# A change to a kernel

A Trainium2 kernel in raw Bass. Each change is traced through the code before it is run; then its result is given, and at the end why.

## The inputs

From the reference program:

~~~python
D_MODEL = 1024
BATCH = 1
SEQ = 1024
DEPTH = 2
N_EVEN = (DEPTH + 1) // 2
N_ODD = DEPTH // 2
LRU_WIDTH = 512
LRU_BLOCKS = 8
LRU_BLOCK = LRU_WIDTH // LRU_BLOCKS
LRU_CONV = 4
LRU_C = 8.0
MLA_HEADS = 8
Q_LORA = 256
KV_LORA = 128
QK_NOPE = 64
QK_ROPE = 32
V_HEAD = 64
ROPE_THETA = 10000.0
Q_BLOCK = 128
EVEN_IN = 2 * LRU_WIDTH + Q_LORA + KV_LORA + QK_ROPE
EVEN_MIX = LRU_WIDTH + MLA_HEADS * V_HEAD
M_HEADS = 4
M_QK = 128
M_V = 256
M_CHUNK = 64
GATE_CAP = 15.0
ODD_IN = 2 * M_HEADS * M_QK + 2 * M_HEADS * M_V + 2 * M_HEADS
ODD_MIX = M_HEADS * M_V
D_FF = 2816
FFN_CONV = 3
EPS = 1e-6
kernel_name = "hybrid_rglru_mla_mlstm_convffn"
~~~

The reference program's inputs, by name, type and shape:

~~~text
x: float32 [1, 1024, 1024]
positions: int32 [1, 1024]
e_norm_g: float32 [1, 1024]
e_w_in: float32 [1, 1024, 1440]
e_lru_conv_w: float32 [1, 4, 512]
e_lru_conv_b: float32 [1, 512]
e_lru_w_a: float32 [1, 8, 64, 64]
e_lru_b_a: float32 [1, 8, 64]
e_lru_w_x: float32 [1, 8, 64, 64]
e_lru_b_x: float32 [1, 8, 64]
e_lru_lambda: float32 [1, 512]
e_q_norm_g: float32 [1, 256]
e_w_qb: float32 [1, 256, 768]
e_kv_norm_g: float32 [1, 128]
e_w_kvb: float32 [1, 128, 1024]
e_w_out: float32 [1, 1024, 1024]
o_norm_g: float32 [1, 1024]
o_w_in: float32 [1, 1024, 3080]
o_b_igate: float32 [1, 4]
o_b_fgate: float32 [1, 4]
o_out_norm_g: float32 [1, 1024]
o_w_out: float32 [1, 1024, 1024]
f_norm_g: float32 [2, 1024]
f_w_up: float32 [2, 1024, 5632]
f_conv_w: float32 [2, 3, 5632]
f_conv_b: float32 [2, 5632]
f_w_down: float32 [2, 2816, 1024]
final_norm_g: float32 [1024]
~~~

## The kernel

This version passes the check below. Parts that the changes do not touch are left out, as marked.

~~~python
from contextlib import ExitStack
import numpy as np
import concourse.bass as bass
from concourse import mybir
ALU = mybir.AluOpType
ACT = mybir.ActivationFunctionType
F32 = mybir.dt.float32
F32R = mybir.dt.float32r
I32 = mybir.dt.int32
AX_X = mybir.AxisListType.X
P = 128
D = 1024
# ... lines 13 to 31 left out
RING = 4
STAGE = 2
# ... lines 34 to 69 left out
        self.eng, self.sem, self.n, self.shift = eng, sem, 0, 0
# ... lines 71 to 86 left out
def build(nc, wt, xt, pos, par, con, wqb, wkvb, wlru, wg, spill, out):
    with ExitStack() as ctx:
# ... lines 89 to 91 left out
        def sem(name):
            if name not in sems:
                sems[name] = ctx.enter_context(nc.semaphore(name))
            return sems[name]
# ... lines 96 to 192 left out
        gaT = at("gaT", m1 + 10 * KB + 768, [P, P])
        gAT = at("gAT", m1 + 11 * KB + 256, [P, P])
        gMT = at("gMT", m1 + 11 * KB + 768, [P, P])
        wgs = at("wgs", q1 + 20 * KB, [P, KT * P])
        wghi = at("wghi", q1 + 24 * KB, [P, KT * P], F32R)
        wglo = at("wglo", q1 + 28 * KB, [P, KT * P], F32R)
        grow = xnf[0:8, 1, :]
        junk = at("junk", m1 + 12 * KB + 768, [P, MV])
        gz, gt, gsp, ga, gnb = (ginfo[:, a:b] for a, b in ((0, 64), (64, 128), (128, 160), (160, 192), (192, 224)))
        gex = ginfo[:, 224:256]
        m_row, m_next, ml_row = ginfo[0:1, 256:288], ginfo[0:1, 260:292], ginfo[0:1, 292:324]
        g_exp = ginfo[:, 384:512]
        g_row = ginfo[0:1, 512:576]
        g_last = ginfo[0:32, 576:577]
        g_mcol = ginfo[0:32, 577:578]
        msw = at("msw", nw, [P, 2, MH * P])
        mkw = at("mkw", nw + 4 * KB, [P, 2, MH * P])
        mnum = at("mnum", nw + 8 * KB, [P, MH, MVA])
        mtx = at("mtx", nw + 12 * KB + 256, [P, MH * P])
        mtmp = at("mtmp", nw + 14 * KB + 256, [P, MVA])
        mhn = at("mhn", nw + 15 * KB + 512, [P, MH, MV])
        identr = at("identr", nw + 19 * KB + 512, [P, P], F32R)
        masksr = at("masksr", 104 * KB + C_MASKQ * 4, [P, P], F32R)
        assert nw + 19 * KB + 512 + P * 4 <= sh
        ident = cons[:, C_ID:C_ID + P]
        ones = cons[:, C_ONE:C_ONE + P]
        tri = cons[:, C_TRI:C_TRI + P]
        maskq = cons[:, C_MASKQ:C_MASKQ + P]
        masks = cons[:, C_MASKS:C_MASKS + P]
        std, rstd = small[:, 0:8], small[:, 8:16]
        eps = small[:, 16:17]
        lcoef, lexp = small[:, 20:24], small[:, 80:84]
        l0, l1, l2, l3 = small[:, 24:28], small[:, 28:32], small[:, 32:36], small[:, 36:40]
        nmax, rsum, rinv = small[:, 40:42], small[:, 84:88], small[:, 44:46]
        mss, mden, mrd, mt2, msd, mrs, msc = (small[:, 48 + 4 * n:52 + 4 * n] for n in range(7))
# ... lines 228 to 233 stand in the diff
        def groups_of(qt):
            return [(a, min(4, qt + 1 - a)) for a in range(0, qt + 1, 4)]
        def pcol(name, i, n=1):
            return pars[:, _cols[name] + i:_cols[name] + i + n]
        ps = psum("ps", [P, 8, HALF])
        halves = [slice(s * HALF, (s + 1) * HALF) for s in range(2)]
        w_landed = [sem(f"w_landed{n}") for n in range(STAGE)]
        w_hi, w_ready, w_used = sem("w_hi"), sem("w_ready"), sem("w_used")
        x_in = [sem(f"x_in{k}") for k in range(KT)]
        x_second = [sem(f"x_second{k}") for k in range(KT)]
        half_done = sem("half_done")
        def block_hi(q):
            return whi[:, 2 + q % 4 // 2, q % 2 * HALF:(q % 2 + 1) * HALF]
        def block_lo(q):
            return wlo[:, 2 + q % 4 // 2, q % 2 * HALF:(q % 2 + 1) * HALF]
        stage_free = [sem(f"stage_free{n}") for n in range(STAGE)]
        block = ctx.enter_context(nc.Block())
        @block.sync
        def _(sp):
            sp.dma_start(pars[:], par).then_inc(sem("pars_in"), 16)
            def load(t, n, round_):
                if n is not None:
                    sp.wait_ge(w_ready, n)
                sp.dma_start(stage[:, round_, :], wt[bass.ds(t * P, P), :]).then_inc(w_landed[round_], 16)
            load(0, None, 0)
            for s in range(2):
                for k in range(KT):
                    sp.dma_start(hT[:, k, halves[s]], xt[k * P:(k + 1) * P, halves[s]]
                                 ).then_inc((x_in, x_second)[s][k], 16)
                    if s == 0 and k == 1:
                        load(1, None, 1)
                    if s == 0 and k == KT - 1:
                        load(2, 1, 0)
                    if s == 1 and k == KT - 1:
                        load(3, 2, 1)
# ... lines 269 to 271 left out
            def tile_loads(first, last):
                with sp.Fori(first // STAGE, last // STAGE) as i:
# ... lines 274 to 338 left out
                pool.wait_ge(sem("norm_acc"), acc_count(name, k - 1, s))
            squares, sums, _ = scratch(name)
            nc.gpsimd.tensor_tensor(sums[:, halves[s]], (squares[:, 0, :] if k == 1 else sums)[:, halves[s]],
                                    squares[:, k % 2, halves[s]], ALU.add).then_inc(sem("norm_acc"), 1)
        @block.gpsimd
        def _(pool):
            def split(r, landed, hi_count, used):
                slot, st = r % RING, r % STAGE
                pool.wait_ge(w_landed[st], landed)
                if used is not None:
                    pool.wait_ge(w_used, used)
                nc.gpsimd.tensor_tensor(whi[:, slot, :], stage[:, st, :], one_col.to_broadcast([P, 1024]),
                                        ALU.mult).then_inc(w_hi, 1)
                rest(r, hi_count)
            def rest(r, hi_count):
                slot, st = r % RING, r % STAGE
                pool.wait_ge(w_hi, hi_count)
                nc.gpsimd.tensor_tensor(wlo[:, slot, :], stage[:, st, :], whi[:, slot, :].bitcast(F32),
                                        ALU.subtract).then_inc(w_ready, 1)
            pool.wait_ge(w_ready, RING)
            def first_tiles(i, hold=None):
                for r in range(RING):
                    if hold is not None and r == RING - 1:
                        pool.wait_ge(*hold)
                    split(r, (i * (RING // STAGE) + r // STAGE + 1) * 16, i * RING + r + 1, (i - 1) * RING + r + 1)
            def lru_rest(j, hi_count):
                pool.wait_ge(sem("act_hi"), hi_count)
                nc.gpsimd.tensor_tensor(alo[:, j, :], ylru[:, j, :], ahi[:, j, :].bitcast(F32),
                                        ALU.subtract).then_inc(sem("lru_split"), 1)
            def head_part(h, part):
                if part < 2:
                    return qf[part][0:QK, :], q_hi[h % 2][0:QK, halves[part]], q_lo[h % 2][0:QK, halves[part]]
                tok = halves[part - 2]
                return kf[0:QK, tok], k_hi[h % 2][0:QK, tok], k_lo[h % 2][0:QK, tok]
            def head_lo(h, part, count):
                src, hi, lo = head_part(h, part)
# ... lines 375 to 389 stand in the diff
            def weight_rest(h):
                pool.wait_ge(sem("wh_in"), 2 * h)
                nc.gpsimd.tensor_tensor(wh_lo[:, h % 2, :].rearrange("p (n c) -> p n c", n=2),
                                        wqb_s[:, :, h * P:(h + 1) * P],
                                        wh_hi[:, h % 2, :].rearrange("p (n c) -> p n c", n=2).bitcast(F32),
                                        ALU.subtract).then_inc(sem("wh_rest"), 1)
            weight_rest(1)
            for n, j in enumerate((0, 1)):
                lru_rest(j, n + 3)
            pool.wait_ge(w_ready, T_L0_OUT + 1)
# ... lines 400 to 409 stand in the diff
                split(t, (t // STAGE + 1) * 16, t + 1, t - RING + 1)
            first_tiles(T_FFN0 // RING - 1)
            first_tiles(T_FFN0 // RING, (sem("norm_ready"), 2 * KT * (wide_before("F0n") + 1)))
            for i in range(T_FFN0 // RING + 1, (T_FFN0 + PLAIN) // RING):
                first_tiles(i)
            def stage_half(r, n):
                return stage[:, r, n * HALF:(n + 1) * HALF]
            def block_rest(L, q, c, src):
                pool.wait_ge(sem(L + "b_hi"), q + 1)
                nc.gpsimd.tensor_tensor(block_lo(c), src, block_hi(c).bitcast(F32), ALU.subtract
                                        ).then_inc(sem(L + "b_ready"), 1)
            def up_blocks(L, sg, sv, landed, i, q, c):
                a11, a12, a21, a22 = stage_half(sg, 0), stage_half(sg, 1), stage_half(sv, 0), stage_half(sv, 1)
                pool.wait_ge(w_landed[sg], landed)
                block_rest(L, q, c, a11)
                pool.wait_ge(w_landed[sv], landed)
                nc.gpsimd.tensor_tensor(s3_tmp[:, :], a11, a21, ALU.subtract).then_inc(sem(L + "b_sum"), 1)
                pool.wait_ge(sem(L + "b_sum"), i * 4 + 1)
                nc.gpsimd.tensor_tensor(a21, a21, a22, ALU.add).then_inc(sem(L + "b_sum"), 1)
                pool.wait_ge(sem(L + "b_sum"), i * 4 + 2)
                pool.wait_ge(sem(L + "b_ready"), q + 1)
                nc.gpsimd.tensor_tensor(a11, a21, a11, ALU.subtract).then_inc(sem(L + "b_sum"), 1)
                pool.wait_ge(sem(L + "b_sum"), i * 4 + 3)
                block_rest(L, q + 1, c + 1, a11)
                block_rest(L, q + 2, c + 2, s3_tmp[:, :])
                block_rest(L, q + 3, c + 3, a21)
                block_rest(L, q + 4, c + 4, a12)
                block_rest(L, q + 5, c + 5, a22)
                pool.wait_ge(sem(L + "b_ready"), q + 6)
                pool.sem_inc(stage_free[sv], 1)
                nc.gpsimd.tensor_tensor(a12, a12, a11, ALU.subtract).then_inc(sem(L + "b_sum"), 1)
                pool.wait_ge(sem(L + "b_sum"), i * 4 + 4)
                block_rest(L, q + 6, c + 6, a12)
                pool.wait_ge(sem(L + "b_ready"), q + 7)
                pool.sem_inc(stage_free[sg], 1)
# ... lines 445 to 478 left out
            def second_tiles(i, hold=None):
                for r in range(RING):
                    if hold is not None and r == RING - 1:
# ... lines 482 to 497 left out
        def pe_sums(pe, name, s, squares):
            bank = norm_banks[name][s]
            def add(src, first, last):
                for c in range(4):
                    mm = nc.tensor.matmul(ps[:, bank, c:c + 1], src[:, (4 * s + c) * P:(4 * s + c + 1) * P], one_col,
                                          start=first and c == 0, stop=last, skip_group_check=True)
# ... lines 504 to 596 left out
        def product3(bank, wcols, slot, rhs_k, k_first, k_last, tok):
            hi, lo = whi[:, slot, wcols], wlo[:, slot, wcols]
# ... lines 599 to 601 left out
        def m_tile(pe, t, slot, banks, evac=None, xn=None):
            pe.wait_ge(w_ready, t + 1)
            for s in range(2):
                if evac is not None:
                    evac(s)
                for k in range(KT):
                    if xn is not None:
                        xn(k, s)
                    mm = product3(ps[:, banks[s], :], slice(k * P, (k + 1) * P), slot,
# ... lines 611 to 753 left out
        def act_mlp(act, ch, L, t0, layer):
# ... lines 755 to 782 left out
            def silu_half(f, s, conv=None):
                act.wait_ge(sem(L + "conv"), f * 4 + (1 + s if conv is None else conv))
# ... lines 785 to 793 left out
            def block(q, c, src, sums=None, landed=None):
                if sums is not None:
                    act.wait_ge(b_sum, sums)
                if landed is not None:
# ... lines 798 to 941 left out
        def dve_mlp(dve, ch, L, t0, layer, next_norm):
# ... lines 943 to 957 left out
            def half_prod(f, s, bank, conv=None):
                dve.wait_ge(sem(L + "silu"), f * 2 + (1 + s))
                dve.wait_ge(sem(L + "conv"), f * 4 + (3 + s if conv is None else conv))
# ... lines 961 to 977 left out
            def piece_lo(name, k, n, hi, out=None):
                dve.wait_ge(sem("t_hi"), t_count(L, name, k))
                dve.wait_ge(sem("t_sum"), t_base(L) + 4 * k + 4)
                nc.vector.tensor_tensor(rpieces[place(k, n)][:, :] if out is None else out, pieces[place(k, n)][:, :],
# ... lines 982 to 1012 left out
            def add(g, n, done, last=False):
                m, s = (n % KT, n // KT) if last else (n // 2, n % 2)
                dve.wait_ge(*done)
                h = hT[:, m, halves[s]]
                if last:
                    bank = LAST_BANKS[n % 4]
                else:
                    bank = 4 + n % (4 if isinstance(g, int) and g == 0 else 3)
                nc.vector.tensor_tensor(h, h, ps[:, bank, :], ALU.add).then_inc(sem(L + "added"), 1)
            def up1(g, i, q, last=False):
# ... lines 1023 to 1028 left out
                if not last:
# ... lines 1030 to 1112 left out
            up1(g, i, q, last=True)
# ... lines 1114 to 1119 left out
            def last_add(n):
                add(g, n, (sem(L + "down"), (g - 1) * (2 * KT - 2) + (2 * KT - 1 + n + 1)) if n < 2 * KT - 1
                    else (b_used, BLOCKS), last=True)
# ... lines 1123 to 1181 left out
        def _(pe):
# ... lines 1183 to 1219 left out
                                         xc[:, s * HALF:(s + 1) * HALF], start=True, stop=True
                                         ).then_inc(sem("lru_pre"), 1)
            pe.wait_ge(sem("const_in"), 16)
            raw_tiles()
            m_tile(pe, 3, 3 % RING, (0, 1), lambda s: pe.wait_ge(sem("xr_out"), s + 1))
            lru_gates(0)
            for j in range(2, LRU_T):
                m_tile(pe, 2 * j, 2 * j % RING, (2, 3),
                       lambda s: pe.wait_ge(sem("gt_out"), 1) if j == 2 else pe.wait_ge(sem("xr_out"), 2 * j + s - 1))
                lru_gates(j - 1)
                m_tile(pe, 2 * j + 1, (2 * j + 1) % RING, (0, 1), lambda s: pe.wait_ge(sem("gt_out"), j))
            t = 2 * LRU_T
            m_tile(pe, t, t % RING, (2, 3), lambda s: pe.wait_ge(sem("xr_out"), 2 * LRU_T + s - 1))
            lru_gates(LRU_T - 1)
            m_tile(pe, t + 1, (t + 1) % RING, (0, 1), lambda s: pe.wait_ge(sem("gt_out"), LRU_T))
            for s in range(2):
                pe_sums(pe, "nk", s, sqb)
            pe.wait_ge(sem("lru_r"), LRU_T)
            m_tile(pe, t + 2, (t + 2) % RING, (4, 5))
            for s in range(2):
                pe_spread(pe, "nk", s, diagb)
            pe.wait_ge(sem("lru_i"), LRU_T)
            def latent_sums(s):
                if s == 1:
                    pe.wait_ge(sem("lat_in"), 3)
                    for half in range(2):
                        pe_sums(pe, "nq", half, sqb)
            m_tile(pe, t + 3, (t + 3) % RING, (6, 7), latent_sums)
            for s in range(2):
                pe_spread(pe, "nq", s, diagb)
            wv = wkvb_s[:, :].rearrange("p (h e) -> p h e", h=HEADS)[:, :, NOPE:NOPE + VH]
            def values(c):
                if c >= 2:
                    pe.wait_ge(sem("v_read"), c - 1)
                nc.tensor.matmul(ps[:, 0 + c % 2, :], lat[:, 2, c * P:(c + 1) * P], wv,
# ... lines 1255 to 1268 stand in the diff
                    for k in range(2):
                        wc = slice(k * P, (k + 1) * P)
                        nc.tensor.matmul(ps[:, bank, :], wh_hi[:, par, wc], lat_hi[:, k, tok], start=(k == 0), stop=False)
                        nc.tensor.matmul(ps[:, bank, :], wh_hi[:, par, wc], lat_lo[:, k, tok], start=False, stop=False)
                        mm = nc.tensor.matmul(ps[:, bank, :], wh_lo[:, par, wc], lat_hi[:, k, tok], start=False,
                                              stop=(k == 1))
                else:
                    mm = nc.tensor.matmul(ps[0:NOPE, bank, :], wk[:, par, :], lat[:, 2, tok], start=True, stop=True)
                mm.then_inc(sem("proj"), 1)
            def project_first(part, bank):
                tok = halves[part % 2]
                if part < 2:
                    for k in range(2):
                        mm = nc.tensor.matmul(ps[:, bank, :], wqb_s[:, k, 0:P], lat[:, k, tok], start=(k == 0),
                                              stop=(k == 1))
                else:
                    mm = nc.tensor.matmul(ps[0:NOPE, bank, :], wkvb_s[:, 0:NOPE], lat[:, 2, tok], start=True, stop=True)
                mm.then_inc(sem("proj"), 1)
# ... lines 1287 to 1293 stand in the diff
                n = (qt + 1) * P
                rows = slice(qt * P, (qt + 1) * P)
                hi, lo = q_hi[par][0:QK, rows], q_lo[par][0:QK, rows]
                for a in range(0, n, HALF):
                    w = min(HALF, n - a)
                    bank = ps[:, b + a // HALF, 0:w]
                    nc.tensor.matmul(bank, hi, k_hi[par][0:QK, a:a + w], start=True, stop=False)
                    nc.tensor.matmul(bank, hi, k_lo[par][0:QK, a:a + w], start=False, stop=False)
                    mm = nc.tensor.matmul(bank, lo, k_hi[par][0:QK, a:a + w], start=False, stop=True)
                mm.then_inc(sem("scores"), 1)
            def transpose(k, step, grp):
                pe.wait_ge(sem("probs"), step + 2)
                for n, (a, w) in enumerate(groups_of(order[k])):
                    pe.wait_ge(sem("pt_read"), grp + n + 1)
                    for kb in range(a, a + w):
                        mm = nc.tensor.transpose(ps[:, 5 + (group_parity[k] + n) % 2, (kb - a) * P:(kb - a + 1) * P],
                                                 pbuf[:, k % 2, kb * P:(kb + 1) * P], ident)
                    mm.then_inc(sem("pt"), 1)
            def weigh(h, k, step, grp):
                pe.wait_ge(sem("o_read"), step + 1)
                qt = order[k]
                o = ps[:, 7, 0:VH]
                for n, (a, w) in enumerate(groups_of(qt)):
                    pe.wait_ge(sem("pt_read"), grp + n + 3)
                    for kb in range(a, a + w):
                        mm = nc.tensor.matmul(o, ptb[:, k % 2, kb * P:(kb + 1) * P],
                                              vtok[:, kb, bass.ds(h * VH, VH)], start=(kb == 0), stop=(kb == qt),
                                              skip_group_check=True)
                mm.then_inc(sem("o"), 1)
            def turn(p, n, last):
                _, first, blocks = turns[n]
                done = max(order.index(b) for b in range(first, first + blocks))
                pe.wait_ge(sem("o_read"), (p * 16 + (8 + done + 1)) + 1)
                if n == 0:
# ... lines 1328 to 1333 stand in the diff
            def head_pair(p, last=False):
                for i in range(16):
                    par, k = i // 8, i % 8
                    step = p * 16 + i
                    grp = p * 24 + (12 * par + groups_before[k])
                    transpose(k, step, grp)
                    j = i + 2
                    if not (last and j >= 16):
# ... lines 1342 to 1349 stand in the diff
                            turn(p, n, last)
            pe.wait_ge(sem("wb_in"), 32)
            pe.wait_ge(sem("kv_normed"), 1)
            for part in (2, 3):
                project_first(part, first_banks[part])
            for c in range(2):
                values(c)
            pe.wait_ge(sem("dve_lat"), 4)
            project_first(1, first_banks[1])
            for c in range(2, 4):
                values(c)
            pe.wait_ge(sem("kpe_ready"), 1)
            project_first(0, first_banks[0])
            for c in range(4, TT):
                values(c)
            pe.wait_ge(sem("v_read"), TT)
            for i in range(2):
                scores(0, 0, i, i)
            with pe.Fori(0, HEADS // 2 - 1) as p:
                head_pair(p)
            head_pair(HEADS // 2 - 1, last=True)
            pe.wait_ge(sem("lru_split"), 2)
            pe.wait_ge(sem("y_read"), len(turns) * (HEADS // 2 - 1) + 1)
            def last_pair_turned(k, s):
                if k == KT - 1 and s == 0:
                    pe.wait_ge(sem("y_read"), len(turns) * (HEADS // 2) + 1)
            def sums_within(k, s):
                if k == 2 and s == 1:
                    pe_sums(pe, "F0n", 0, sqf)
                if k == 6 and s == 1:
                    pe_spread(pe, "F0n", 0, diagf)
            for m in range(KT):
                m_tile(pe, T_L0_OUT + m, (T_L0_OUT + m) % RING, (2 * (1 - m % 2), 2 * (1 - m % 2) + 1),
                       lambda s: pe.wait_ge(sem("L0res"), 2 * m + s + 1),
                       last_pair_turned if m == 0 else sums_within if m == KT - 1 else None)
            pe_mlp(pe, "F0", T_FFN0, "n1")
# ... lines 1386 to 1432 left out
            with pe.Fori(0, 2) as n:
                for j in range(4):
                    slot = slot_of(T_L1_V + j)
                    pe.wait_ge(w_ready, n * 4 + (T_L1_V + j + 1))
                    for c in range(TT):
# ... lines 1438 to 1441 left out
                        for kk in range(2):
# ... lines 1443 to 1445 left out
                            nc.tensor.matmul(ps[:, c, :], ahi[:, k, tok], whi[:, slot, cols], start=(k == 0),
                                             stop=False)
                            nc.tensor.matmul(ps[:, c, :], alo[:, k, tok], whi[:, slot, cols], start=False,
                                             stop=False)
                            mm = nc.tensor.matmul(ps[:, c, :], ahi[:, k, tok], wlo[:, slot, cols], start=False,
# ... lines 1451 to 1563 left out
        def _(act):
# ... lines 1565 to 1628 left out
                if j + 2 < LRU_T:
                    gate_weights(j + 2)
                if j == 1:
                    act.wait_ge(sem("lru_const"), 3)
                    nc.scalar.activation(tab[64:128, :], lat[64:128, 1, :], ACT.Sin,
                                         scale=cons[64:128, C_ROPE + 3:C_ROPE + 4]).then_inc(sem("tab_ready"), 1)
            t = 2 * LRU_T
            act.dma_start(wqb_s[:], wqb).then_inc(sem("wb_in"), 16)
            act.wait_ge(sem("lat_in"), 1)
            for s in range(2):
                act_square(act, "nk", 0, s, lat[:, 2, :], sqb)
            for s in range(2):
                act_std(act, "nk", s)
            for k in range(2):
                act.wait_ge(sem("lat_in"), k + 2)
                for s in range(2):
                    act_square(act, "nq", k, s, lat[:, k, :], sqb)
            for s in range(2):
                act_std(act, "nq", s)
            act.wait_ge(sem("wb_in"), 32)
            act.wait_ge(sem("kv_normed"), 1)
            act.wait_ge(sem("lat_in"), 3)
            def head_weights(h, par):
                if not isinstance(h, int) or h >= 2:
                    act.wait_ge(sem("proj"), h * 4 - 4)
                nc.scalar.copy(wh_hi[:, par, :].rearrange("p (n c) -> p n c", n=2),
                               wqb_s[:, :, bass.ds(h * P, P)]).then_inc(sem("wh_in"), 1)
                nc.scalar.copy(wk[:, par, :], wkvb_s[:, bass.ds(h * P, NOPE)]).then_inc(sem("wh_in"), 1)
            head_weights(1, 1)
            act.wait_ge(w_used, T_L0_OUT)
            act.wait_ge(sem("ylru"), LRU_T)
            for j in (2, 3, 0, 1):
                nc.scalar.copy(ahi[:, j, :], ylru[:, j, :]).then_inc(sem("act_hi"), 1)
            def values_out(c):
                act.wait_ge(sem("v_mm"), c + 1)
# ... lines 1664 to 1672 stand in the diff
                    nc.scalar.copy(kf[0:NOPE, halves[s]], ps[0:NOPE, bank, :]).then_inc(sem("k_nope"), 1)
            def first_key_hi(s):
                act.wait_ge(sem("k_nope"), s + 1)
                act.wait_ge(sem("kpe_ready"), 1)
                act.wait_ge(w_ready, T_L0_OUT + 1)
                nc.scalar.copy(k_hi[0][0:QK, halves[s]], kf[0:QK, halves[s]]).then_inc(sem("qk_hi"), 1)
            def first_query_hi(n, s):
                act.wait_ge(sem("q_turned"), n + 1)
                act.wait_ge(sem("lru_split"), 2)
                nc.scalar.copy(q_hi[0][0:QK, halves[s]], qf[s][0:QK, :]).then_inc(sem("qk_hi"), 1)
            def exps(k, step):
                n = (order[k] + 1) * P
                act.wait_ge(sem("nmax"), step + 1)
                b = 1 + 2 * (k % 2)
                sc = ps[:, b:b + 2, :].rearrange("p a b -> p (a b)")[:, 0:n]
                nc.scalar.activation(pbuf[:, k % 2, 0:n], sc, ACT.Exp, bias=nmax[:, k % 2:k % 2 + 1],
                                     accum_out=rsum[:, k % 4:k % 4 + 1]).then_inc(sem("probs"), 1)
            def turned(k, step, grp):
                act.wait_ge(sem("o"), step + 1)
                for n, (a, w) in enumerate(groups_of(order[k])):
                    act.wait_ge(sem("pt"), grp + (n + 1))
                    nc.scalar.copy(ptb[:, k % 2, a * P:(a + w) * P],
                                   ps[:, 5 + (group_parity[k] + n) % 2, 0:w * P]).then_inc(sem("pt_read"), 1)
            def y_hi(p, n):
                _, first, blocks = turns[n]
                act.wait_ge(sem("yt"), (p * 3 + (n + 1)) + 1)
                hi = ahi[:, bass.ds(p + LRU_T, 1), first * P:(first + blocks) * P]
                nc.scalar.copy(hi.rearrange("p a b -> p (a b)"),
                               ps[:, 0, 0:blocks * P]).then_inc(sem("y_hi"), 1)
            def head_pair(p, last=False):
                for i in range(16):
                    par, k = i // 8, i % 8
                    if not (last and i == 15):
                        exps((i + 1) % 8, p * 16 + (i + 1))
                    turned(k, p * 16 + i, p * 24 + (12 * par + groups_before[k]))
# ... lines 1708 to 1715 stand in the diff
                nope(0, part, first_banks[part], n)
            for c in range(2):
                values_out(c)
            act.wait_ge(sem("kpe_ready"), 1)
            nope(0, 1, first_banks[1], 2)
            values_out(2)
            for s in range(2):
                first_key_hi(s)
            act.wait_ge(sem("dve_lat"), 4)
            for k in range(2):
                nc.scalar.copy(lat_hi[:, k, :], lat[:, k, :]).then_inc(sem("act_hi"), 1)
            values_out(3)
            nope(0, 0, first_banks[0], 3)
            values_out(4)
            first_query_hi(0, 1)
            first_query_hi(1, 0)
            values_out(5)
            for c in range(6, TT):
                values_out(c)
            exps(0, 0)
            with act.Fori(0, HEADS // 2 - 1) as p:
                head_pair(p)
            head_pair(HEADS // 2 - 1, last=True)
            act.wait_ge(sem("o"), 8 * HEADS + 2)
            for k in range(KT):
                act.dma_start(hT[:, k, :], xt[k * P:(k + 1) * P, :]).then_inc(x_in[k], 16)
            act_squares(act, "F0n", lambda k, s: act.wait_ge(sem("L0res"), 2 * k + s + 5), 2 * KT - 2)
            act_rounds(act, "F0n")
            act_mlp(act, ch, "F0", T_FFN0, 0)
            last_added = 2 * KT * (FG - 1) + 4
            act_squares(act, "n1", lambda k, s: act.wait_ge(sem("F0added"), last_added + KT * s + k + 1), KT + 2)
            act.dma_start(spill, hT[:, :, :].rearrange("p a b -> p (a b)")).then_inc(sem("spilled"), 16)
            act.dma_start(wgs[:], wg).then_inc(sem("wg_in"), 16)
            act_rounds(act, "n1")
            act.wait_ge(sem("wg_in"), 16)
# ... lines 1751 to 1867 left out
        def _(dve):
            ch = Chain(dve, sem("dve_chain"))
            for name in ("y_read", "o_read"):
# ... lines 1871 to 2005 left out
                nc.vector.tensor_tensor(lat[:, n, :], spread_banks(bank), rbc[:, :], ALU.mult
                                        ).then_inc(sem("lat_in"), 1)
            t = 2 * LRU_T
            dve.wait_ge(sem("tab_ready"), 1)
            latent(2, t, 2)
            branch_input(LRU_T - 1)
            branch_scan(LRU_T - 1)
            latent(0, t + 1, 0)
            for s in range(2):
                dve_diagonal(dve, ch, "nk", s, diagb)
            dve.wait_ge(sem("ylru"), LRU_T)
            tabr = lg[64:128, :]
            ch.link(nc.vector.tensor_tensor(tabr, tab[64:128, :], rbc[64:128, :], ALU.mult))
            dve.wait_ge(sem("lat_in"), 1)
            dve.wait_ge(sem("norm_bc"), nbase("nk", "half") + 2)
            nc.vector.scalar_tensor_tensor(out=lat[:, 2, :], in0=lat[:, 2, :], scalar=pcol("kv_g", 0),
                                           in1=spread_banks(2), op0=ALU.mult, op1=ALU.mult
                                           ).then_inc(sem("kv_normed"), 1)
            latent(1, t + 2, 4)
            for s in range(2):
                dve_diagonal(dve, ch, "nq", s, diagb)
            for n, j in enumerate((2, 3)):
                dve.wait_ge(sem("act_hi"), n + 1)
                nc.vector.tensor_tensor(alo[:, j, :], ylru[:, j, :], ahi[:, j, :].bitcast(F32),
                                        ALU.subtract).then_inc(sem("dve_lat"), 1)
            dve.wait_ge(sem("norm_bc"), nbase("nq", "half") + 2)
            for k in range(2):
                nc.vector.scalar_tensor_tensor(out=lat[:, k, :], in0=lat[:, k, :], scalar=pcol("q_g", k),
                                               in1=spread_banks(4), op0=ALU.mult, op1=ALU.mult
                                               ).then_inc(sem("dve_lat"), 1)
            dve.wait_ge(w_used, T_L0_OUT)
            a32, b32 = slice(NOPE, QK), slice(QK, P)
            kr = spread_banks(6)
            nc.vector.tensor_tensor(rt1[a32, :], kr[a32, :], lg[a32, :], ALU.mult)
            ch.link(nc.vector.tensor_tensor(rt2[a32, :], kr[b32, :], lg[b32, :], ALU.mult))
# ... lines 2041 to 2047 stand in the diff
                nc.vector.scalar_tensor_tensor(out=rt1[a32, half], in0=ps[a32, bank, :], scalar=QK_SCALE,
                                               in1=tab[a32, halves[s]], op0=ALU.mult, op1=ALU.mult)
                ch.link(nc.vector.scalar_tensor_tensor(out=rt2[a32, half], in0=ps[b32, bank, :], scalar=QK_SCALE,
                                                       in1=tab[b32, halves[s]], op0=ALU.mult, op1=ALU.mult))
                nc.vector.tensor_tensor(qf[s][a32, :], rt1[a32, half], rt2[a32, half], ALU.add
                                        ).then_inc(sem("q_turned"), 1)
            def maxima(k, step):
                n = (order[k] + 1) * P
                b = 1 + 2 * (k % 2)
                sc = ps[:, b:b + 2, :].rearrange("p a b -> p (a b)")
                dve.wait_ge(sem("scores"), step + 1)
                if not isinstance(step, int) or step >= 1:
                    dve.wait_ge(sem("probs"), step)
                ch.link(nc.vector.tensor_tensor(sc[:, n - P:n], sc[:, n - P:n], maskq, ALU.add))
                nc.vector.tensor_reduce(nmax[:, k % 2:k % 2 + 1], sc[:, 0:n], AX_X, ALU.max,
                                        negate=True).then_inc(sem("nmax"), 1)
            def outputs(p, par, k, step):
                dve.wait_ge(sem("probs"), step + 2)
                ch.link(nc.vector.reciprocal(rinv[:, k % 2:k % 2 + 1], rsum[:, k % 4:k % 4 + 1]))
                dve.wait_ge(sem("o"), step + 3)
                if par == 0:
                    dve.wait_ge(sem("yt"), p * 3 + 1)
                nc.vector.tensor_scalar(opair[:, order[k], par * VH:(par + 1) * VH],
                                        ps[:, 7, 0:VH],
                                        rinv[:, k % 2:k % 2 + 1], None, ALU.mult).then_inc(sem("o_read"), 1)
            def y_lo(p, n):
                _, first, blocks = turns[n]
                tok = slice(first * P, (first + blocks) * P)
                dve.wait_ge(sem("y_hi"), p * 3 + (n + 1))
                hi = ahi[:, bass.ds(p + LRU_T, 1), tok].rearrange("p a b -> p (a b)")
                lo = alo[:, bass.ds(p + LRU_T, 1), tok].rearrange("p a b -> p (a b)")
                nc.vector.tensor_tensor(lo, ps[:, 0, 0:blocks * P], hi.bitcast(F32), ALU.subtract
                                        ).then_inc(sem("y_read"), 1)
            def head_pair(p, last=False):
                for i in range(16):
# ... lines 2083 to 2094 stand in the diff
            for k in range(2):
                dve.wait_ge(sem("act_hi"), LRU_T + k + 1)
                nc.vector.tensor_tensor(lat_lo[:, k, :], lat[:, k, :], lat_hi[:, k, :].bitcast(F32), ALU.subtract
                                        ).then_inc(sem("dve_lat"), 1)
            for i in range(2):
                maxima(i, i)
            with dve.Fori(0, HEADS // 2 - 1) as p:
                ch.enter(p, 36)
                head_pair(p)
            ch.leave(HEADS // 2 - 1)
            head_pair(HEADS // 2 - 1, last=True)
            dve_out(dve, ch, "L0", T_L0_OUT, 32, "F0n", "f_g0")
            dve_norm(dve, ch, "F0n", "f_g0")
            dve_mlp(dve, ch, "F0", T_FFN0, 0, "n1")
            dve.sem_inc(sem("L1res"), 4)
            dve_norm(dve, ch, "n1", "o_g")
            dve.wait_ge(sem("wg_hi"), 1)
            nc.vector.tensor_tensor(wglo[:], wgs[:], wghi[:].bitcast(F32), ALU.subtract).then_inc(sem("wg_split"), 1)
            dve.wait_ge(sem("gates_pe"), GATES["g_pre"])
            nc.vector.tensor_tensor(gz, ps[:, 6, 0:8 * TT], pcol("gate_b", 0, 8 * TT), ALU.add
                                    ).then_inc(sem("gates_dve"), 1)
            dve.wait_ge(sem("gates_pe"), GATES["g_cum"])
            tv = gt.rearrange("p (c g) -> p c g", c=TT)
            nc.vector.scalar_tensor_tensor(out=ga.rearrange("p (c g) -> p c g", c=TT), in0=tv[:, :, 0:MH],
                                           scalar=GATE_CAP, in1=ps[:, 5, 0:32].rearrange("p (c g) -> p c g", c=TT),
                                           op0=ALU.mult, op1=ALU.add).then_inc(sem("gates_dve"), 1)
            nc.vector.tensor_copy(gnb, ps[:, 5, 0:32]).then_inc(sem("gates_dve"), 1)
            dve.wait_ge(sem("gates_pe"), GATES["g_turned"])
            ch.link(nc.vector.tensor_copy(gaT[0:32, :], ps[0:32, 6, 0:P]))
            nc.vector.tensor_tensor_scan(gAT[0:32, :], gaT[0:32, :], gaT[0:32, :], -BIG, ALU.max, ALU.max
                                         ).then_inc(sem("gates_dve"), 1)
            nc.vector.tensor_copy(g_last, ps[0:32, 6, 2 * P - 1:2 * P]).then_inc(sem("gates_dve"), 1)
            dve.wait_ge(sem("gates_pe"), GATES["g_rows"])
            nc.vector.memset(ginfo[0:1, 256:260], 0.0)
            ch.link(nc.vector.tensor_copy(g_row, ps[0:1, 7, 0:64]))
            for h in range(MH):
# ... lines 2131 to 2314 left out
    par = np.zeros((P, NPAR), np.float32)
# ... lines 2316 to 2358 left out
~~~

## The check

Each version is built for the chip and then run in the instruction-level simulator with its race detector on. The run must end, and the outputs must be finite and agree with the reference within bounds. A version can fail by a data race, a semaphore race, a deadlock, NaN or inf, wrong values, a read of memory that it has not written, or a refusal by the build. The simulator fills memory that was never written with NaN and refuses most reads of bytes that still belong to an earlier tile. The race detector takes semaphore waits and drains, with what follows from them, as order. Queue order serves between TensorE's matmuls and transposes, except in the row-tile case below; on another engine it does not order a compute instruction's write after an earlier compute instruction's read, whatever the distance. It also counts as data races, when nothing orders them, two engines on one PSUM bank and 32-partition quadrant, reads included; two matmuls from different row tiles of one tiling mode into one bank and quadrant; and two Pool instructions in which different Q7 cores both read or both write the same 16 partitions, the cores being counted from each operand's start partition. A wait on an engine's compute instruction covers its earlier compute instructions. Most reads of SBUF or PSUM bytes last written under another tensor's name are refused, padding included.

## Change 1, to the kernel above

~~~diff
--- before.py
+++ after.py
@@ -228,6 +228,8 @@
         one_col = ones[:, 0:1]
         order = [6, 7, 0, 1, 4, 5, 2, 3]
         turns = [(4, 6, 2), (5, 0, 2), (7, 2, 4)]
+        parts_at = {1: 1, 2: 2, 3: 3, 5: 0}
+        part_place = {1: 0, 2: 1, 3: 2, 0: 3}
         groups_before = [sum(1 if q < 4 else 2 for q in order[:k]) for k in range(TT)]
         group_parity = [g % 2 for g in groups_before]
         first_banks = (7, 4, 2, 3)
@@ -375,15 +377,15 @@
                 pool.wait_ge(sem("qk_hi"), count)
                 nc.gpsimd.tensor_tensor(lo, src, hi.bitcast(F32), ALU.subtract).then_inc(sem("qk_lo"), 1)
             def head_split(h, part):
-                if part == 0:
+                if part == 1:
                     pool.wait_ge(w_used, T_L0_OUT)
                     if h >= 2:
                         pool.wait_ge(sem("scores"), TT * (h - 1))
-                pool.wait_ge(sem("q_turned" if part < 2 else "k_nope"), 2 * h + part % 2 + 1)
+                pool.wait_ge(sem("q_turned" if part < 2 else "k_nope"), 2 * h + (2 - part if part < 2 else part - 1))
                 src, hi, _ = head_part(h, part)
                 nc.gpsimd.tensor_tensor(hi, src, one_col[0:QK, :].to_broadcast([QK, HALF]), ALU.mult
                                         ).then_inc(sem("qk_hi"), 1)
-                head_lo(h, part, 4 * h + part + 1)
+                head_lo(h, part, 4 * h + part_place[part] + 1)
             with pool.Fori(1, T_L0_OUT // RING) as i:
                 first_tiles(i)
             split(T_L0_OUT, (T_L0_OUT // STAGE + 1) * 16, T_L0_OUT + 1, T_L0_OUT - RING + 1)
@@ -400,10 +402,11 @@
             for n, part in enumerate((2, 3, 1, 0)):
                 head_lo(0, part, n + 1)
             for h in range(1, HEADS):
-                for part in range(4):
+                for part in (1, 2, 3):
                     head_split(h, part)
                 if h + 1 < HEADS:
                     weight_rest(h + 1)
+                head_split(h, 0)
             for t in range(T_L0_OUT + 1, T_L0_OUT + RING):
                 if t == T_L0_OUT + 2:
                     pool.wait_ge(sem("scores"), TT * HEADS)
@@ -1255,14 +1258,14 @@
                                  start=True, stop=True).then_inc(sem("v_mm"), 1)
             def project(h, par, part):
                 bank = 0
-                if part == 0:
+                if part == 1:
                     pe.wait_ge(sem("wh_in"), h * 2)
                     pe.wait_ge(sem("wh_rest"), h)
                     pe.wait_ge(sem("dve_lat"), 6)
-                if part in (0, 3):
-                    pe.wait_ge(sem("k_nope"), h * 2 + part // 3)
+                if part in (1, 2):
+                    pe.wait_ge(sem("q_turned"), h * 2 + part - 1)
                 else:
-                    pe.wait_ge(sem("q_turned"), h * 2 + part)
+                    pe.wait_ge(sem("k_nope"), h * 2 + (1 if part == 3 else 2))
                 s = part % 2
                 tok = halves[s]
                 if part < 2:
@@ -1287,7 +1290,7 @@
             def scores(h, par, k, step):
                 qt = order[k]
                 if k in (0, 2):
-                    pe.wait_ge(sem("qk_lo"), h * 4 + (3 if isinstance(step, int) and step < 2 else 4))
+                    pe.wait_ge(sem("qk_lo"), h * 4 + (3 if k == 0 else 4))
                 if not isinstance(step, int) or step >= 2:
                     pe.wait_ge(sem("probs"), step)
                 b = 1 + 2 * (k % 2)
@@ -1328,6 +1331,8 @@
                     pe.wait_ge(sem("k_nope"), p * 4 + (4 if last else 6))
                 else:
                     pe.wait_ge(sem("y_read"), p * 3 + n + 1)
+                    if n == 1 and not last:
+                        pe.wait_ge(sem("q_turned"), p * 4 + 6)
                 for b in range(blocks):
                     mm = nc.tensor.transpose(ps[:, 0, b * P:(b + 1) * P], opair[:, first + b, :], ident)
                 mm.then_inc(sem("yt"), 1)
@@ -1342,8 +1347,10 @@
                         scores(p * 2 + j // 8, (j // 8) % 2, j % 8, p * 16 + j)
                     if i == 0:
                         pe.wait_ge(sem("y_read"), p * 3 + 1)
-                    if k < 4 and not (last and par == 1):
-                        project(p * 2 + par + 1, 1 - par, k)
+                    if k in parts_at and not (last and par == 1):
+                        if par == 1 and parts_at[k] == 0:
+                            pe.wait_ge(sem("y_read"), p * 3 + 2)
+                        project(p * 2 + par + 1, 1 - par, parts_at[k])
                     weigh(p * 2 + par, k, step, grp)
                     for n, (slot, _, _) in enumerate(turns):
                         if par == 1 and slot == k:
@@ -1664,9 +1671,9 @@
                 nc.scalar.copy(vtok[:, c, :], ps[:, 0 + c % 2, :]).then_inc(sem("v_read"), 1)
             def nope(h, part, bank=0, place_=None):
                 s = part % 2
-                act.wait_ge(sem("proj"), h * 4 + ((part if place_ is None else place_) + 1))
-                if place_ is None and part == 0:
-                    act.wait_ge(sem("qk_lo"), h * 4)
+                act.wait_ge(sem("proj"), h * 4 + ((part_place[part] if place_ is None else place_) + 1))
+                if place_ is None and part < 2:
+                    act.wait_ge(sem("qk_lo"), h * 4 - part)
                 if part < 2:
                     nc.scalar.mul(qf[s][0:NOPE, :], ps[0:NOPE, bank, :], QK_SCALE).then_inc(sem("q_nope"), 1)
                 else:
@@ -1708,8 +1715,8 @@
                     for n, (slot, _, _) in enumerate(turns):
                         if par == 1 and k == min(slot + 1, 7):
                             y_hi(p, n)
-                    if k < 4 and not (last and par == 1):
-                        nope(p * 2 + par + 1, k)
+                    if k in parts_at and not (last and par == 1):
+                        nope(p * 2 + par + 1, parts_at[k])
                     if k == 4 and not last:
                         head_weights(p * 2 + par + 2, par)
             for n, part in enumerate((2, 3)):
@@ -2041,7 +2048,7 @@
             nc.vector.tensor_tensor(kf[a32, :], rt1[a32, :], rt2[a32, :], ALU.add).then_inc(sem("kpe_ready"), 1)
             def rotate(h, s, bank=0, place_=None):
                 half = slice(0, HALF)
-                n = s if place_ is None else place_
+                n = 1 - s if place_ is None else place_
                 dve.wait_ge(sem("q_nope"), h * 2 + (n + 1))
                 if place_ is None or n:
                     dve.wait_ge(sem("q_turned"), h * 2 + n)
@@ -2083,12 +2090,16 @@
                     par, k = i // 8, i % 8
                     if not (last and i >= 14):
                         maxima((i + 2) % 8, p * 16 + (i + 2))
-                    if k < 2 and not (last and par == 1):
-                        rotate(p * 2 + par + 1, k)
+                    if k == 1 and not (last and par == 1):
+                        rotate(p * 2 + par + 1, 1)
+                    if par == 1 and k == 5:
+                        y_lo(p, 0)
                     outputs(p, par, k, p * 16 + i)
                     for n, (slot, _, _) in enumerate(turns):
-                        if par == 1 and k == min(slot + 1, 7):
+                        if n > 0 and par == 1 and k == min(slot + 1, 7):
                             y_lo(p, n)
+                    if k == 5 and not (last and par == 1):
+                        rotate(p * 2 + par + 1, 0)
             for n, s in enumerate((1, 0)):
                 rotate(0, s, first_banks[s], n)
             dve.wait_ge(sem("proj"), 4)
~~~

### Trace

1. Hunks in order.
 - Constants: `parts_at = {1:1, 2:2, 3:3, 5:0}` (k to part) and `part_place = {1:0, 2:1, 3:2, 0:3}`.
 - Pool `head_split`: entry waits move to part 1; q_turned/k_nope counts and the qk_hi count change.
 - Pool loop: parts 1, 2, 3, then `weight_rest(h+1)`, then part 0.
 - PE `project`: entry waits at part 1; bank 0 freed by other counts.
 - PE `scores`: qk_lo 3 at k==0, 4 at k==2.
 - PE `turn`: n==1 also waits q_turned p*4+6.
 - PE `head_pair`: projections at k=1,2,3,5; y_read p*3+2 before part 0 when par==1.
 - ACT `nope`: proj count by place, qk_lo wait for parts 0 and 1. ACT loop follows `parts_at`.
 - DVE `rotate`: n = 1-s. DVE loop: rotate(.,1) at k==1, rotate(.,0) at k==5, y_lo(0) before outputs at k==5.

2. Semaphore order per head h. PE proj counts: 4h+1 (part 1), +2 (part 2), +3 (part 3), +4 (part 0). `nope` waits proj `h*4 + place+1`: consistent. q_nope: part 1 gives 2h+1, part 0 gives 2h+2. `rotate(h,1)` waits q_nope 2h+1 and `rotate(h,0)` 2h+2; q_turned 2h and 2h+1 beforehand. k_nope: part 2 gives 2h+1, part 3 gives 2h+2. `head_split` part 1 waits q_turned 2h+(2-1)=2h+1; part 0 waits 2h+2; part 2 waits k_nope 2h+1; part 3 waits 2h+2. All match.

3. Which token blocks do parts cover? Part 1 is query half 1 (qt 4..7), part 0 half 0 (qt 0..3), parts 2 and 3 key halves 0 and 1. `order = [6,7,0,1,4,5,2,3]`: k=0,1 need query half 1 and all keys, i.e. three parts; k=2 (qt 0) needs part 0, the fourth. `qk_lo` for h>=1 is incremented in the order 1,2,3,0 on Pool, so 4h+3 means parts 1,2,3 and 4h+4 all. For head 0 the order is (2,3,1,0): 3 gives keys and half 1. Correct. The lo waits qk_hi 4h+place+1; Pool alone raises qk_hi for h>=1, and head 0's ACT raises four. Consistent.

4. Bank 0 chain in `project`, h=p*2+par+1.
 Part 1 waits `q_turned >= h*2`: both turns of the prior head. Previous users of bank 0 also include the turns' transposes and `values`.
 Part 2 waits q_turned 2h+1, after rotate(h,1) read the rope rows; that rotate waited q_nope 2h+1, so ACT's read of the nope rows is also over.
 Part 3 waits k_nope 2h+1: ACT read part 2. Part 0 waits k_nope 2h+2: part 3 read. In the diff `h*2 + (1 if part == 3 else 2)` gives that.
 Next head's part 1 waits q_turned 2h+2, which closes part 0.

5. Turns against bank 0. `turns = [(4,6,2),(5,0,2),(7,2,4)]`, par==1 only, at k=4 (n=0), k=5 (n=1), k=7 (n=2).
 PE order for par 1, p=0: part 1 at k=1, part 2 at k=2, part 3 at k=3, turn 0 at k=4 (waits k_nope p*4+6). For h=2p+2, 2h+2=4p+6: part 3 read. At k=5: wait y_read p*3+2, project part 0, weigh, then turn 1 waits y_read p*3+2 and q_turned p*4+6 = 2h+2. rotate(h,0) done, so bank 0 is free.
 The bias: y_read is seeded once on DVE (`for name in ("y_read", "o_read")`), so p*3+2 means one y_lo of this pair. With y_lo(0) as that one, turn 0's bank is read by DVE; y_lo waits y_hi p*3+1, so ACT's read is over as well. Turn 2 waits y_read p*3+3, after y_lo(1). Next pair part 1 at k=1: `if i == 0: wait y_read p*3+1`, with p the new pair, equals 3 prior turns+1. Good.
 For par 0 part 0 at k=5 there is no turn in between; par 0's turn lines are guarded by par==1. Last pair: turn 0 waits k_nope p*4+4; h=2p+1 gives 2h+2=4p+4, part 3. But bank 0 then last held part 0 of h=2p+1, projected at par 0 k=5, read by ACT and then `rotate` raising q_turned to 2h+2=4p+4. Is turn 0 of the last pair ordered after that? It comes at par 1 k=4. PE passed `scores` for h=2p+1, k=2, which waited qk_lo h*4+4; that needs Pool's part 0 split, hence q_turned 4p+4. PE issues those scores at j=10, i=8. Closed.

6. Deadlock, par 0 to par 1. Scores j=10 (k=2, par 1) is issued at PE i=8, needing qk_lo of part 0 projected at i=5. Scores j=8 at i=6 needs parts 1,2,3 from i=1..3.
 ACT: at i=5 it runs exps(6), turned(5), then nope(h,0). turned at i=5 waits o >= step+1, supplied by weigh of earlier steps. PE's part 0 projection at i=5 waits k_nope 2h+2, from ACT i=3. Closed.
 DVE at i=5: maxima i+2=7 (scores 7, issued at PE i=5 before project), outputs(5) waits `o` step+3, then rotate(h,0) waiting q_nope from ACT i=5. DVE i=6 maxima(j=8) needs scores 8, PE i=6, needing qk_lo 4h+3 only. Scores 8 is available without part 0.
 Pool reaches part 0 after `weight_rest(h+1)`, which waits wh_in 2(h+1), from ACT `head_weights(h+1)` at k==4 (p*2+par+2 = h+1). That waits proj (h+1)*4-4 = 4h.

7. Is overwriting head weights at k=4 safe now that part 0 of head h is projected at k=5? `head_weights(p*2+par+2, par)` writes `wh_hi[:, par]`, and head h+1 has parity par; head h=2p+par+1 uses `1 - par` in `project`. So the buffer belongs to head h-1, whose last projection (part 0) made proj reach 4(h-1)+4 = 4h. The wait is exactly 4h. For wh_lo, `weight_rest(h+1)` writes slot (h+1)%2, last read by head h-1; wh_in 2(h+1) follows that proj wait. wk likewise. Closed.
 For h=7, no weight_rest; `k == 4 and not last` limits the weights to heads through 7. Good.

8. qf, kf, q_hi reuse. `qf[s]` is written by ACT nope for part 1: waits `qk_lo >= 4h-1`, part 0: `4h`. Part 1 of head h-1 is Pool's first of four, qk_lo 4(h-1)+1 <= 4h-1: closed. Could the 4h-1 leave kf reads unfinished? Head h-1 parts 2 and 3 raise 4h-2 and 4h-1, so parts 2 and 3 of head h may write kf. Head 0, h=1: qk_lo 3 in order 2,3,1 covers both keys and qf[1]. Good. Part 0 waits 4h for qf[0].
 DVE rotate writes rope rows of qf[s] after q_nope, which follows the ACT wait. The kf rope rows are fixed.
 `rt1`, `rt2` reuse between rotates: `q_turned >= h*2+n` is waited. Closed for DVE.
 q_hi[h%2] rewriting: Pool part 1 waits scores TT*(h-1), all scores through head h-2, the last user of that parity. Scores count in step order, so it closes for all parts. h=1 uses w_used T_L0_OUT.

9. Deadlock in par 1, k=4..7. PE i=12: transpose, scores j=14, weigh(4), turn 0 waiting `o_read >= p*16+8+done+1+1`. For turn 0, blocks 6,7 are at order index 0,1: done=1, so early. yt rises to p*3+2.
 ACT i=13 (k=5): exps(6), turned(5), then y_hi(0) (slot+1=5), then nope(h,0).
 PE i=13: transpose(5), scores j=15, wait y_read p*3+2. That needs DVE y_lo(0), now at DVE k=5 before outputs(5), after maxima(j=15). Scores 15 was issued before the wait. y_lo(0) waits y_hi, at ACT k=5 after turned(5), which waits `o >= p*16+13+1` and pt from transpose(5), issued earlier. With the seed of o used elsewhere (`o >= step+3` in outputs of step means weigh(step) is count step+3), step+1 is weigh(step-2): supplied. exps(6) needs nmax of step 14, made at DVE i=12. Closed.
 Had y_lo(0) stayed after outputs(5), outputs would need weigh(5), issued after PE's wait; the move breaks that cycle.
 PE then projects part 0, weighs 5 (pt_read from turned(5), o_read step+1), and turn 1 waits q_turned 4p+6, from DVE rotate at k=5 after outputs(5), which waits weigh(5), already issued. Also turn 1 needs o_read for blocks 0,1 (k=2,3): done=3. No cycle: ACT nope(h,0) waits qk_lo 4h.

10. That qk_lo 4h at par 1, h=2p+2: Pool's part 0 of head 2p+1, needed for scores long before. At par 0, k=1, h=2p+1: nope part 1 waits 4h-1, head 2p parts 1,2,3, and scores of head 2p already passed. Pool part 1 for head h waits scores 8(h-1): for h=2p+2, 16p+8, the scores of steps before par 1: done by PE i=5 of par 0. At h=1, scores are not needed. Closed.
 Pool part 1 of the next head follows part 0 of this one, whose inputs arrive at k=5; the next arrive at k=1 of the next eight. Part 0's `weight_rest` wait has ACT k==4 before it, and ACT reaches that before its k=5. Closed.

11. PE i=8..10 check, p=0: scores j=10 at i=8 waits part 0's split. Before it, PE's weigh(7) and transposes are issued. DVE i=5 rotate waits q_nope from ACT i=5, which waits proj 4h+4 from PE i=5. ACT exps(6) at i=5 needs nmax step 6, DVE i=4. No cycle.
 Project part 1 at i=1 waits `wh_rest >= h`; weight_rest(h) ran before Pool's part 0 of h-1, and weight_rest(1) first. Part 2 at i=2 waits rotate at DVE i=1, which runs after maxima(3) and before outputs(1). ACT nope part 1 at i=1 follows turned(1). Closed. In the last pair, y_lo(0) at k=5 still runs and PE turn 1 waits it.

12. Last pair, y_lo timing: y_lo(0) at k=5 before `outputs`; opair rewriting by outputs with par 0 waits yt p*3+1. y_lo(1) at k=6, y_lo(2) at k=7, in order. `y_hi` stays at slot+1. PE turn 2 at i=15 waits y_read p*3+3, DVE k=6, whose outputs(6) needs weigh(6), issued. Closed. Bank 0 two-engine overlap between ACT y_hi and DVE y_lo is ordered by y_hi; between ACT nope(0) and DVE rotate(0) by q_nope. ACT nope of part 0 follows y_lo(0) through the projection.

13. Dynamic operands: the added waits use expressions affine in p (`p*4+6`, `h*4 - part`), same form as existing ones. `scores` at p in the loop for h*4+3 is affine too. DVE `ch.enter(p, 36)` counts chain links per pair: four rotates... The number of `ch.link` calls is unchanged: 16 maxima, 16 outputs, 4 rotates, 36. But the order in an iteration is also the same across iterations, so counts remain consistent.

14. Weighing: no fault appears. The riskiest new access is PE's part 0 projection into bank 0 between turns 0 and 1, closed by `pe.wait_ge(sem("y_read"), p * 3 + 2)` and after it by `q_turned, p * 4 + 6`. The chained cycle at k=5 is opened by moving y_lo(0) ahead of outputs. The forecast is a pass; residual doubt lies in Chain and lines left out.

Verdict before the run: it passes the check (chance of passing: 82 in 100).

### Result

The version passed the check. It also gave the right result on a Trainium2 chip.

## Why change 1 passed

A near version deadlocked:

~~~text
DeadlockException: Deadlock detected!
simulate(): machine quiescent with 8 timeline(s) still parked — deadlock:
  Core 0: PE waits for DVE, DVE waits for PE.
  The program has branches, so an instruction said to be still to come may never run.
  Core 0: PE is stuck at I-3116 (RegisterAlu, just before kernel.py:1274): y_read (Sem174) is 1 and must be >= 2. DVE I-13677 (TensorTensor, kernel.py:2086) would add 1, but comes 2 instructions after I-13675, where DVE is stuck; 5 more instructions would add to it.
[cut]
~~~

From that version to this one:

~~~diff
--- before.py
+++ after.py
@@ -2093,7 +2093,9 @@
                     if k == 1 and not (last and par == 1):
                         rotate(p * 2 + par + 1, 1)
+                    if par == 1 and k == 5:
+                        y_lo(p, 0)
                     outputs(p, par, k, p * 16 + i)
                     for n, (slot, _, _) in enumerate(turns):
-                        if par == 1 and k == min(slot + 1, 7):
+                        if n > 0 and par == 1 and k == min(slot + 1, 7):
                             y_lo(p, n)
                     if k == 5 and not (last and par == 1):
~~~

The tight place is the second head of a pair at `k == 5`, where bank 0 must pass from turn 0 to part 0. On PE the order is `pe.wait_ge(sem("y_read"), p * 3 + 2)`, then `project` of part 0, then `weigh`. `y_read` starts from the seed, and each `y_lo` adds one, so for `p = 0` the wait needs 2: the seed plus `y_lo(0, 0)`.

On DVE, `outputs` at that step waits `o` at `step + 3`, which the `weigh` of the same step raises. In the near version `y_lo(p, 0)` ran at `k == min(slot + 1, 7)`, that is 5, but after `outputs`. PE then waited for `y_lo`, and DVE waited for a `weigh` that PE had not reached. The message shows this: `y_read` is 1 and must be >= 2, and the adding instruction I-13677 comes 2 instructions after I-13675, where DVE is stuck, likely the wait or write in `outputs`.

In this version `if par == 1 and k == 5: y_lo(p, 0)` stands before `outputs`, and `n > 0` keeps it from running twice. What it needs is free by then: `y_hi` for turn 0 follows `turned(5)`, which asks `o` for `step + 1`, the `weigh` two steps earlier. The rule, that a wait must not depend on work queued behind it, follows from the code and the message.

The trace in hindsight. The forecast was right. Step 9 decided it: it traced PE, ACT and DVE at `k == 5`, and it named the cycle that would exist if `y_lo(0)` stayed after `outputs(5)`, which is the near version's deadlock. Steps 4 and 5 hold: bank 0 goes over at `q_turned` 2h and 2h+1, `k_nope` 2h+1 and 2h+2, and turn 1 at 4p+6. Step 13's 36 links are 16 maxima, 16 outputs and 4 rotates, but it rested on the `Chain` body, which is left out; the pass settles that doubt for the simulator. The chip run gave the right result.

To carry over. When work sharing a PSUM bank moves to a later slot in a pipelined loop, check that each new wait's producer stands ahead, on its own engine, of any instruction that needs what the waiting engine issues after that wait.
